# SSD, MLP and HGRN layers over a shared residual, with final norm

A Trainium2 kernel in Tile, and a series of changes to it. Each change is traced through the code, then its result is given.

The kernel keeps a 1024-wide residual for 544 tokens in the SBUF tile `xa` and updates it through `ssd`, `mlp`, `hgrn` and `finish`. Weights arrive by DMA in units of 1024 columns, and operands are split into float32r high and low parts for the Tensor Engine. Side work is written as Python generators, which `background` puts on two queues and `tick` advances, so their pacing sets the order in which instructions are written. In `hgrn`, `levels` builds each head's attention blocks in `att`, `values` transposes the values, and `states` updates the recurrent states and forms the normalised output. The framework tracks every tile's reads and writes, adds the semaphores from them, and frees a slot after the tile's last access.

## The inputs

The reference program's inputs, by name, type and shape:

~~~text
x_prompt: float32 [1, 512, 1024]
x_sample: float32 [8, 4, 1024]
state_ssd_conv: float32 [1, 8, 3, 3072]
state_ssd_ssm: float32 [1, 8, 32, 64, 128]
state_hgrn: float32 [1, 8, 8, 128, 128]
norm_mix_w: float32 [2, 1024]
norm_mlp_w: float32 [2, 1024]
norm_f_w: float32 [1024]
ssd_w_in: float32 [1, 1024, 5152]
ssd_conv_w: float32 [1, 4, 3072]
ssd_conv_b: float32 [1, 3072]
ssd_dt_bias: float32 [1, 32]
ssd_a_log: float32 [1, 32]
ssd_d: float32 [1, 32]
ssd_norm_w: float32 [1, 2048]
ssd_w_out: float32 [1, 2048, 1024]
hgrn_w_in: float32 [1, 1024, 4096]
hgrn_lb_raw: float32 [1, 1024]
hgrn_norm_w: float32 [1, 1024]
hgrn_w_out: float32 [1, 1024, 1024]
mlp_w_up: float32 [2, 1024, 4096]
mlp_w_down: float32 [2, 4096, 1024]
~~~

## The kernel

This version passes the check below. Parts that the changes do not touch are left out, as marked.

~~~python
import dataclasses
from contextlib import ExitStack
import numpy as np
import concourse.bass as bass
import concourse.tile as tile
from concourse import mybir
from concourse._compat import with_exitstack
F32 = mybir.dt.float32
F32R = mybir.dt.float32r
I32 = mybir.dt.int32
AF = mybir.ActivationFunctionType
ALU = mybir.AluOpType
ADD, SUB, MUL, MAX, MIN = ALU.add, ALU.subtract, ALU.mult, ALU.max, ALU.min
P = 128
D = 1024
KT = D // P
NP_ = 512
NS = 32
T = NP_ + NS
HF = T // 2
SEQS = 8
EPS = 1e-5
G = 4
def _order(text):
    seen, found = {}, []
    for x in text.split():
        n, x = (int(x[0]), x[1:]) if x[0].isdigit() else (1, x)
        for _ in range(n):
            j = seen.get(x, 0)
            seen[x] = j + 1
            found.append((x[0], int(x[1]), j))
    return found
ORDER = _order("4z0 6i0 6i1 4z1 3i2 o0 i2 o0 i2 o0 i2 o0 2i3 o1 i3 o1 i3 o1 i3 o1 i3 4z2 4z3 4o2 4o3")
PACE = (1.1, 0.9, 1.4, 0.8)
PACE_LEVELS, PACE_STATES = 1.8, 1.6
U_SSD_IN = 0
U_SSD_OUT = U_SSD_IN + 40
U_MLP = U_SSD_OUT + 16
U_HGRN_IN = U_MLP + 64
U_HGRN_OUT = U_HGRN_IN + 32
U_MLP2 = U_HGRN_OUT + 8
N_UNITS = U_MLP2 + 64
SLOTS = (("p1", 0), ("p2", 1), ("n6", 3), ("q7", 4), ("n5", 6), ("p3", 9), ("q4", 12))
MLP_GROUPS = 4
# ... lines 45 to 48 left out
    def slots():
        found = sorted((7 * i + t, name, u) for i, u in enumerate(pairs) for name, t in SLOTS)
        return [x[1:] for x in found]
# ... lines 52 to 67 left out
V_CONVB = 40
V_CONVW = 64
V_D = 160
V_SSDN = 176
V_HGRNN = 192
V_LB = 200
N_VEC = 208
@with_exitstack
def trunk(ctx: ExitStack, tc: tile.TileContext, io):
    nc = tc.nc
    PS = bass.MemoryType.PSUM
    const = ctx.enter_context(tc.tile_pool(name="const", bufs=1))
    pers = ctx.enter_context(tc.tile_pool(name="pers", bufs=1))
    wraw = ctx.enter_context(tc.tile_pool(name="wraw", bufs=3))
    wcv = ctx.enter_context(tc.tile_pool(name="wcv", bufs=4))
    psb = ctx.enter_context(tc.tile_pool(name="psb", bufs=2, space=PS))
    psm = ctx.enter_context(tc.tile_pool(name="psm", bufs=4, space=PS))
    dram = ctx.enter_context(tc.tile_pool(name="dram", bufs=1, space=bass.MemoryType.DRAM))
    xa = pers.tile([P, KT, T], F32, name="x")
    x = [xa[:, k] for k in range(KT)]
    vec = const.tile([P, N_VEC], F32, name="vec")
    ident = const.tile([P, P], F32, name="ident")
    ones = const.tile([P, 2], F32, name="ones")
    nc.vector.memset(ones, 1.0)
    warm = const.tile([P, 2], F32, name="warm")
    nc.scalar.activation(warm, ones, AF.Exp)
    nc.scalar.dma_start(vec, io["vec"])
    first = [wraw.tile([P, 1024], F32, tag="raw", name=f"raw{i}") for i in range(2)]
    for u, c, k in ((0, 0, 0), (0, 512, 1), (1, 0, 2), (1, 512, 4), (None, 0, 6)):
        if u is not None:
            nc.sync.dma_start(first[u][:, c : c + 512], io["W"][u][:, c : c + 512])
        k1 = k + 1 if k < 2 else k + 2
        nc.sync.dma_start(xa[:, k:k1], io["xT"][:, k:k1])
    ssq = const.tile([P, T], F32, name="ssq")
    nc.gpsimd.memset(ssq, 0.0)
    nt = ctx.enter_context(tc.tile_pool(name="nt", bufs=2))
    cold = psm.tile([P, 512], F32, tag="mx", name="cold")
# ... lines 105 to 134 left out
    def load_next():
        kind, u = loads[state["load"]]
        state["load"] += 1
        if kind == "u":
            raw = wraw.tile([P, 1024], F32, tag="raw", name=f"raw{u}")
            nc.sync.dma_start(raw, io["W"][u])
        elif kind == "a22":
            raw = mp["w"].tile([P, 512], F32, tag="a22", bufs=1, name=f"a22_{u}")
            nc.sync.dma_start(raw, io["W"][u + 1][:, 512:])
        else:
            raw = mp["w"].tile([P, 1024], F32, tag="v", bufs=2, name=f"v{u}")
# ... lines 146 to 152 left out
    def pinned(ins):
        tc.keep_in_program_order(ins)
    def split(raw, hi, lo, eng=None):
        nc.scalar.copy(hi, raw)
        (eng or nc.vector).tensor_tensor(lo, raw, hi.bitcast(F32), SUB)
# ... lines 158 to 187 left out
    def halves(tag, u):
        return [wcv.tile([P, 512], F32R, tag=tag, name=f"{tag}{u}_{a}") for a in range(2)]
    def added(u):
        return 3 < u < U_MLP and u % 3 == 0
    def added_low(u):
        raw = loaded["u", u]
        lo = sp["w"].tile([P, 1024], F32R, tag="wlo", bufs=1, name=f"wlo{u}")
        nc.scalar.activation(lo, raw, AF.Copy, scale=-1.0)
        lows[u] = [lo[:, :512], lo[:, 512:]]
        for a in range(2):
            nc.gpsimd.dma_start(lows[u][a], io["W"][u][:, 512 * a : 512 * a + 512], accum_op=ADD)
    def form(name, u):
        a1 = loaded["u", u]
        v = loaded.get(("v", u))
        if name == "n6":
            s2 = mp["w"].tile([P, 512], F32, tag="s2", bufs=1, name=f"s2_{u}")
# ... lines 204 to 212 left out
        hi = wcv.tile([P, 512], F32R, tag="whi", name=f"fh{u}_{name}")
        lo = wcv.tile([P, 512], F32R, tag="wlo", name=f"fl{u}_{name}")
        split(raw, hi, lo)
        return [hi], [lo]
    def halves_of(job):
        return 2 if job[0][0] == "u" else 1
    def ahead():
        while state["conv"] < len(jobs) and state["live"] + halves_of(jobs[state["conv"]]) <= 4:
            state["live"] += halves_of(jobs[state["conv"]])
            conv_unit()
    def take(key):
        i = place[key]
        if mp:
            ahead()
            assert state["conv"] > i
        else:
            while state["conv"] <= min(i + 1, len(jobs) - 1) and jobs[state["conv"]][0][0] == "u":
                conv_unit()
        return ready.pop(key)
    def unit(u):
        return take(("u", u))
    queues = [[], []]
    def tick():
        for q in queues:
            if q:
                q[0][1] -= 1
                while q and q[0][1] <= 0:
                    step(q)
    def step(q):
        try:
            q[0][1] += next(q[0][0])
        except StopIteration:
            left = q.pop(0)[1]
            if q:
                q[0][1] += left
    def background(gen, name, after=None, q=0, wait=1.0):
        i = len(queues[q])
        if after is not None:
            i = max([k + 1 for k, e in enumerate(queues[q]) if e[2] == after], default=0)
        queues[q].insert(i, [gen, wait if i == 0 else 0.0, name])
    def drain(name):
        for q in queues:
            while any(e[2] == name for e in q):
                step(q)
    def block(w, c):
        return w[c // 512][:, c % 512 : c % 512 + P]
# ... lines 259 to 274 left out
    def acc_tile(name):
        return psb.tile([P, 2, 512], F32, tag="acc", name=name)
    def mx(name):
        return psm.tile([P, 512], F32, tag="mx", name=name)
    def v3(t):
        return t.rearrange("p (a b) -> p a b", a=2)
    def newton(ms, n, at=None):
        p = ms.shape[0]
        if at is None:
            r, t, m = (nt.tile([P, n], F32, tag=f"nw{c}", name=f"nw{c}")[:p] for c in "rtm")
        else:
            r, t, m = at
        nc.vector.tensor_scalar(r.bitcast(I32), ms.bitcast(I32), -0.5, 1597463007.0, MUL, ADD)
        nc.vector.tensor_scalar(m, ms, -0.5, None, MUL)
        for _ in range(3):
            nc.vector.tensor_tensor(t, r, r, MUL)
            nc.vector.tensor_tensor(t, t, m, MUL)
            nc.vector.scalar_tensor_tensor(r, t, 1.5, r, ADD, MUL)
        return r
    def column_sums(ps, parts, n):
        for i, t in enumerate(parts):
            for j in range(4):
                nc.tensor.matmul(
                    ps[32 * j : 32 * j + 32, :n], ones[:, 0:1].to_broadcast([P, 32]), t[:, j * n : (j + 1) * n],
                    start=(i == 0), stop=(i == len(parts) - 1), tile_position=(0, 32 * j),
                )
    def spread(pss, r, n):
        for e in range(2):
            for a in range(2):
                rows = slice(64 * a, 64 * a + 64)
                c = 64 * a + 32 * e
                nc.tensor.matmul(
                    pss[a][:, e * n : (e + 1) * n], ident[rows, c : c + 1].to_broadcast([64, P]), r[rows],
                    start=True, stop=True, tile_position=(64 * a, 0),
                )
    def rstd_steps(scale, name, res, where, wait):
# ... lines 311 to 313 left out
        rb = where.tile([P, T], F32, tag="rb", bufs=1, name=f"{name}_rb")
# ... lines 315 to 323 left out
    def scaled_split(t, col, hi, lo):
        nc.scalar.activation(hi, t, AF.Copy, scale=col)
        nc.vector.scalar_tensor_tensor(lo, t, col, hi.bitcast(F32), MUL, SUB)
    def add_squares(t, first, name):
        if first:
            nc.scalar.activation(ssq[:, :T], t, AF.Square)
        else:
            sq = nt.tile([P, 571], F32, tag="t", name=name)[:, :T]
            nc.scalar.activation(sq, t, AF.Square)
            nc.vector.tensor_tensor(ssq[:, :T], ssq[:, :T], sq, ADD)
    uops = [None] * KT
    def new_uops(k, name):
        uops[k] = [pers.tile([P, T], F32R, tag=f"u{c}{k}", name=f"u{c}{k}_{name}") for c in "hl"]
        return uops[k]
    def pre_norm(v0):
        def tile_done(k):
            scaled_split(x[k], vec[:, v0 + k : v0 + k + 1], *new_uops(k, v0))
            add_squares(x[k], k == 0, f"sq{v0}_{k}")
        return tile_done
    xw = []
    def weighted(k):
        xw.append(pers.tile([P, T], F32, tag=f"uh{k}", name=f"xw{k}"))
        return xw[k]
    def last_norm(k):
        nc.scalar.activation(weighted(k), x[k], AF.Copy, scale=vec[:, V_NF + k : V_NF + k + 1])
        add_squares(x[k], k == 0, f"sqf_{k}")
    def add_to_x(m, ps, then):
        with tc.high_priority():
            nc.vector.tensor_tensor(v3(x[m]), ps[:, :, :HF], v3(x[m]), ADD)
        if then is not None:
            then(m)
    def ssd(then):
        es = ExitStack()
        cp = es.enter_context(tc.tile_pool(name="s_const", bufs=1, reuse_waits="tile"))
        pool = es.enter_context(tc.tile_pool(name="s_pool", bufs=1, reuse_waits="tile"))
        p2 = es.enter_context(tc.tile_pool(name="s_p2", bufs=2, reuse_waits="tile"))
        sp["w"] = pool
        wdt = pool.tile([P, KT, NS], F32, tag="bt", name="wdt")
        nc.scalar.dma_start(wdt, io["w_dt"])
        cmask = cp.tile([P, P], F32, name="cmask")
        nc.sync.dma_start(cmask, io["cmask"])
        smask = cp.tile([NS, NS], F32, name="smask")
        nc.sync.dma_start(smask, io["smask"])
        cm = cp.tile([P, SEQS * NS + NS], F32, name="cm")
        nc.gpsimd.memset(cm, 0.0)
        seqrow = cp.tile([P, SEQS], F32, name="seqrow")
        nc.sync.dma_start(seqrow, io["seqrow"])
        sel = cp.tile([P, NS], F32, name="sel")
        nc.sync.dma_start(sel, io["sel"])
        csts = {}
        def conv_state(g):
            csts[g] = cst = cp.tile([P, 6, SEQS, 3], F32, tag="cst", bufs=2, name=f"cst{g}")
            for a, b, n in ((0, 4 * g, 4), (4, 16 + g, 1), (5, 20 + g, 1)):
                nc.sync.dma_start(cst[:, a : a + n], io["conv_in"][:, b : b + n])
        conv_state(0)
        vh = cp.tile([P, V_D - V_CONVB], F32, name="vh")
        nc.vector.tensor_scalar(vh, vec[:, V_CONVB:V_D], 0.5, None, MUL)
        nwh = cp.tile([P, 16], F32, name="nwh")
# ... lines 382 to 384 left out
        xh = [pool.tile([P, 4, T], F32R, tag="y", bufs=2, name=f"xh{i}") for i in range(2)]
        xops = []
        for k in range(KT):
            lo = pool if k < 4 else p2
            lo = lo.tile([P, T], F32R, tag=f"yh{k}" if k < 4 else ("BT", "CT")[k % 2], name=f"xl{k}")
# ... lines 390 to 392 left out
        for k in range(KT):
            sq = pool.tile([P, T], F32, tag="st" if k % 2 else "xs", bufs=6 if k % 2 else 5, name=f"sn_sq{k}")
# ... lines 395 to 406 left out
        def conv_tile(u, ct, cst, dst, rep):
# ... lines 408 to 410 left out
            pre = p2.tile([P, 571], F32, tag="pre", name=f"pre{ct}")
# ... lines 412 to 419 left out
            acc_ = pool.tile([P, 571], F32, tag="cacc", name=f"cacc{ct}")
# ... lines 421 to 425 left out
            th_ = nt.tile([P, 571], F32, tag="t", name=f"th{ct}")
# ... lines 427 to 435 left out
        def zs_tile(u, g=0, j=0):
            if g == G - 1 and j < 3:
                if j < 2:
                    return p2.tile([P, T], F32, tag="pre", name=f"zs{u}")
                return pool.tile([P, T], F32, tag="cacc", name=f"zs{u}")
            return pool.tile([P, T], F32, tag="zs", bufs=5, name=f"zs{u}")
        def z_product(u, ops=uops):
            w = unit(u)
            ps = acc_tile(f"ps{u}")
            products(ps, w, ops, True, True)
            return ps
        def silu2(u, zs, z):
            th = nt.tile([P, 571], F32, tag="t", name=f"thz{u}")[:, :T]
            nc.scalar.activation(v3(th), z, AF.Tanh, scale=0.5)
            nc.vector.scalar_tensor_tensor(v3(zs), v3(th), 1.0, z, ADD, MUL)
# ... lines 451 to 476 left out
        def normed():
            for k in range(KT):
                t = pool.tile([P, T], F32, tag="st", bufs=6, name=f"xn{k}")
                nc.vector.scalar_tensor_tensor(t, x[k], vec[:, V_NMIX0 + k : V_NMIX0 + k + 1], rb, MUL, MUL)
                split(t, *new_uops(k, "s"))
                yield 0.8
        rb = None
        def scan(g, BT, CT, xs, par):
# ... lines 485 to 490 left out
            hT = pool.tile([P, 512], F32, tag="hT", name=f"hT{g}")
            def rows(c):
                w = pool.tile([P, 8, P], F32, tag="st", bufs=6, name=f"w{g}_{c}")
                nc.gpsimd.dma_start(w, cum_d[hs, c * P : (c + 1) * P].partition_broadcast(P))
                ws_.append(w)
            def weights(c):
                w = ws_[c]
                if c > 0:
                    E = es_[c] = pool.tile([P, 512], F32, tag="E", bufs=2, name=f"E{g}_{c}").rearrange("p (j t) -> p j t", t=P)
# ... lines 500 to 509 left out
            def tokens(c):
# ... lines 511 to 513 left out
                xd = pool.tile([P, 8, 64], F32, tag="xd", bufs=2, name=f"xd{g}_{c}")
# ... lines 515 to 517 left out
                xt = pool.tile([P, 8, 64], F32, tag="xt", bufs=2, name=f"xt{g}_{c}")
# ... lines 519 to 540 left out
            def before(c):
                cs = slice(c * P, (c + 1) * P)
                E = es_.pop(c)
                pi = mx(f"pi{g}_{c}")
                for j in range(4):
                    nc.tensor.matmul(pi[:, j * P : (j + 1) * P], hT[:, j * P : (j + 1) * P], CT[:, cs], start=True, stop=True)
                nc.vector.tensor_tensor(E, pi.rearrange("p (j t) -> p j t", t=P), E, MUL)
                nc.vector.tensor_tensor(y[:, :, cs], y[:, :, cs], E, ADD)
            def states():
                q = len(sts)
                st = pool.tile([P, 2, 512], F32, tag="st", bufs=6, name=f"st{g}_{q}")
                nc.sync.dma_start(st, io["ssm_in"][g][:, 2 * q : 2 * q + 2])
                sts.append(st)
            def weighted(c):
                nc.vector.tensor_tensor(ws_[c], ws_[c], cb[:, c : c + 1, :].to_broadcast([P, 8, P]), MUL)
# ... lines 556 to 562 left out
            y = yr[g] = pool.tile([P, 4, T], F32, tag="y", bufs=2, name=f"y{g}")
# ... lines 564 to 574 left out
            bt = pool.tile([P, 4, P], F32, tag="bt", name=f"bt{g}")
            with tc.high_priority():
                nc.scalar.copy(bt.rearrange("p a b -> p (a b)"), pbt)
            cb = pool.tile([P, 512], F32, tag="cb", name=f"cb{g}").rearrange("p (a b) -> p a b", b=P)
# ... lines 579 to 614 left out
            xd = pool.tile([P, 8, 64], F32, tag="xd", bufs=2, name=f"xds{g}")
# ... lines 616 to 618 left out
            xt = pool.tile([P, 8, 64], F32, tag="xt", bufs=2, name=f"xts{g}")
# ... lines 620 to 622 left out
            xq = pool.tile([P, 512], F32R, tag="cb", name=f"xq{g}").rearrange("p (h q) -> p h q", q=64)
# ... lines 624 to 631 left out
            bq = pool.tile([P, P], F32R, tag="bq", name=f"bq{g}")
            nc.scalar.copy(bq, pbs[:, :P])
            nc.vector.tensor_tensor(bq[64:], pbs[64:, :P], bq[64:].bitcast(F32), SUB)
            cbs = pool.tile([NS, NS], F32, tag="cbs", name=f"cbs{g}")
            nc.vector.tensor_tensor(cbs, pbs[:NS, P : P + NS], smask, MUL)
            ws = pool.tile([P, 512], F32, tag="E", bufs=2, name=f"ws{g}")[:NS, :256].rearrange("p (h t) -> p h t", t=NS)
# ... lines 638 to 644 left out
            bm = pool.tile([P, SEQS, P], F32R, tag="st", bufs=6, name=f"bm{g}")
# ... lines 646 to 658 left out
            ysc = pool.tile([P, 8, 64], F32, tag="E", bufs=2, name=f"ysc{g}")
# ... lines 660 to 689 left out
        def gated_norm(g, zs, ops):
# ... lines 691 to 701 left out
            yl = pool.tile([P, 4, T], F32R, tag="y", bufs=2, name=f"yl{g}")
            for j in range(4):
                yh = pool.tile([P, T], F32R, tag=f"yh{j}", name=f"yh{g}_{j}")
# ... lines 705 to 710 left out
        def dt_product():
            wd = pool.tile([P, KT, NS], F32, tag="E", bufs=2, name="wd")
# ... lines 713 to 725 left out
            pdx = pool.tile([P, 640], F32, tag="xs", bufs=5, name="pdx")
# ... lines 727 to 731 left out
        def dt_steps(pdx):
            tmp = pool.tile([P, 5, 160], F32, tag="st", bufs=6, name="dt_tmp")
            dcon = pool.tile([P, 448], F32, tag="st", bufs=6, name="dt_const")
# ... lines 735 to 741 left out
            def ch(t):
                return t.rearrange("p (c h) -> p c h", h=NS)
# ... lines 744 to 759 left out
            tok = cp.tile([P, 2, 5, NS], F32, name="tok")
# ... lines 761 to 765 left out
            md = pool.tile([NS, SEQS, NS], F32, tag="st", bufs=6, name="dt_md")
# ... lines 767 to 781 left out
            cumx = pool.tile([NS, T], F32, tag="xs", bufs=5, name="cumx")
            nc.scalar.copy(cumx[:, :NP_], pt[:NS])
            nc.scalar.copy(cumx[:, NP_:], pe[:NS, 256:288])
            cum_d = dram.tile([NS, T], F32, name="cum_d")
            nc.sync.dma_start(cum_d, cumx)
            nc.scalar.copy(tok[:, 1].rearrange("p c h -> p (c h)"), pc[:, :160])
            ttok = cp.tile([P, 5, NS], F32, name="ttok")
            nc.vector.tensor_tensor(ttok, ch(pc[:, 160:320]), tok[:, 1], SUB)
            dec = cp.tile([P, NS, 12], F32, name="dec")
# ... lines 791 to 794 left out
            etok = cp.tile([P, NS], F32, name="etok")
# ... lines 796 to 798 left out
        def input_unit(u, g, j):
            if j == 0 and g < G - 1:
                conv_state(g + 1)
            if j < 4:
                t = pool.tile([P, 640], F32, tag="xs", bufs=5, name=f"xs{g}_{j}")
            else:
                t = p2.tile([P, 640 if j == 4 else T], F32, tag="BC"[j - 4] + "T", name=f"BC{g}_{j}")
# ... lines 806 to 810 left out
        def gate_unit(u, g, j):
            zs = zs_tile(u, g, j)
            z = z_product(u)
            with tc.high_priority():
                silu2(u, zs, z[:, :, :HF])
            zss[g].append(zs)
            if j == 3:
                both(g)
        def both(g):
            if len(xbc[g]) == 6 and len(zss[g]) == 4:
                background(gated_norm(g, zss[g], ops[g]), f"gate{g}", f"scan{g}")
        def out_unit(u, g, j):
            if j == 0:
                drain(f"gate{g}")
            w = unit(u)
            for i in range(2):
                ps = acc_tile(f"po{g}_{j}_{i}")
                products(ps, w, ops[g], True, True, i * P, 2 * P)
                add_to_x(2 * j + i, ps, then if g == G - 1 else None)
# ... lines 830 to 842 left out
    def mlp(name, plan, v0, then, last=False):
        es = ExitStack()
        pool = es.enter_context(tc.tile_pool(name=f"{name}_pool", bufs=4, reuse_waits="tile"))
        gp = es.enter_context(tc.tile_pool(name=f"{name}_g", bufs=8, reuse_waits="tile"))
        ws = es.enter_context(ExitStack())
        tp = ws.enter_context(tc.tile_pool(name=f"{name}_t", bufs=8, reuse_waits="tile"))
        mp["w"] = ws.enter_context(tc.tile_pool(name=f"{name}_w", bufs=2, reuse_waits="tile"))
# ... lines 850 to 855 left out
        def operands():
            yield from rstd_steps(1.0 / D, name, res, nt, wait=3)
            yield 3
            for k in range(4):
                n = []
                for j in (k, k + 4):
                    n.append(pool.tile([P, T], F32, tag="a", name=f"{name}_n{j}"))
                    nc.vector.scalar_tensor_tensor(n[-1], x[j], vec[:, v0 + j : v0 + j + 1], res[0], MUL, MUL)
                b11, b12, b21, b22 = n[0][:, :HF], n[0][:, HF:], n[1][:, :HF], n[1][:, HF:]
                bo = [gp.tile([P, HF], F32R, tag=f"b1{c}{k}", bufs=1, name=f"{name}_b1{c}{k}") for c in "hl"]
# ... lines 866 to 868 left out
                bo = [gp.tile([P, T], F32R, tag=f"b2{c}{k}", bufs=1, name=f"{name}_b2{c}{k}") for c in "hl"]
# ... lines 870 to 873 left out
                t12, t34 = (tp.tile([P, T], F32, tag=f"t{c}", name=f"{name}_t{c}{k}") for c in "hl")
# ... lines 875 to 882 left out
        def split_sums():
            for k, t, (n1, n2) in sorted(sums, key=lambda e: e[0]):
                bo = [pers.tile([P, T], F32R, tag=f"u{c}{k}", name=f"{name}_t{c}{k}") for c in "hl"]
                split(t, *bo)
                fops[n1, k % 4] = [t[:, :HF] for t in bo]
                fops[n2, k % 4] = [t[:, HF:] for t in bo]
                yield 0.5
            for i in (4, 6):
                square_forms(first + i, squares[i], squares[i + 1])
                yield 1
        background(operands(), name, wait=3)
        def up(u):
            w = unit(u)
            ps = acc_tile(f"pm{u}")
            products(ps, w, uops, True, True, run=8 if u in by_load else 0)
            return ps
        def g_tiles(u, a):
            nc.scalar.activation(a, a, AF.Square)
            gh = gp.tile([P, T], F32R, tag="gh", name=f"gh{u}")
            gl = gp.tile([P, T], F32R, tag="gl", name=f"gl{u}")
            split(a, gh, gl)
            g[u] = (gh, gl)
        def squared_relu(u, ps):
            a = pool.tile([P, T], F32, tag="a", name=f"a{u}")
            nc.vector.scalar_tensor_tensor(v3(a), ps[:, :, :HF], 0.0, v3(res[0]), MAX, MUL)
            g_tiles(u, a)
            i = u - first
            squares[i] = a
            if i in (1, 3):
                square_forms(u - 1, squares.pop(i - 1), squares.pop(i))
        banks = {}
        squares = {}
        def square_forms(u, a0, a1):
# ... lines 916 to 925 left out
            for i, (t, n1, n2) in enumerate(((a1, "q4", "n6"), (a0, "n5", "q7"))):
                th, tl = (tp.tile([P, T], F32R, tag=f"t{c}", name=f"{name}_g{c}{u}_{i}") for c in "hl")
# ... lines 928 to 930 left out
        def release(n):
            state["live"] -= n
        def seventh(name_, u):
# ... lines 934 to 953 left out
            if keep:
                with tc.high_priority():
                    d[keep] = pool.tile([P, HF], F32, tag=keep, bufs=1 + (keep == "sv"), name=f"{keep}_{u}")
                    nc.scalar.copy(d[keep], ps)
            if down:
                m = r - 8
                x1, x2 = ([x[i][:, :HF], x[i][:, HF:]] for i in (m, m + 1))
                at = {"p1": x1[0], "p2": x1[0], "p3": x1[1], "n6": x2[0], "q4": x2[0], "n5": x2[1], "q7": x2[1]}[name_]
                if keep:
                    nc.vector.tensor_tensor(at, at, d[keep], ADD if name_ == "p1" else SUB)
                else:
                    with tc.high_priority():
# ... lines 966 to 969 left out
            with tc.high_priority():
                if name_ in ("p1", "n6"):
                    d[name_] = pool.tile([P, T], F32, tag="a", name=f"a{u}_{name_}")
                if name_ == "p2":
                    nc.vector.tensor_tensor(d["p1"][:, :HF], ps, d["s1"], ADD)
                if name_ == "n5":
                    nc.vector.tensor_tensor(d["n6"][:, HF:], d["c"], d["sw"], SUB)
                if name_ == "q4":
                    nc.vector.tensor_tensor(d["n6"][:, :HF], ps, d["sv"], SUB)
                if name_ == "p3":
                    nc.scalar.activation(d["p1"][:, HF:], ps, AF.Relu)
# ... lines 981 to 991 left out
        for x_ in plan:
            if x_[0] == "u":
# ... lines 994 to 997 left out
                release(2)
                if len(held) == 2 or res:
                    if not res:
                        while not res:
# ... lines 1002 to 1031 left out
    def hgrn(then):
        es = ExitStack()
        cp = es.enter_context(tc.tile_pool(name="h_const", bufs=1, reuse_waits="tile"))
        pool = es.enter_context(tc.tile_pool(name="h_pool", bufs=2, reuse_waits="tile"))
        lmask = cp.tile([P, 5, NS], F32, name="lmask")
        nc.sync.dma_start(lmask, io["lmask"])
        idm = cp.tile([P, NS], F32, name="idm")
        nc.sync.dma_start(idm, io["sel"])
        slmask = cp.tile([NS, 3, NS], F32, name="slmask")
        nc.sync.dma_start(slmask, io["slmask"])
        qm = cp.tile([P, SEQS * NS], F32, name="h_qm")
        nc.gpsimd.memset(qm, 0.0)
        att = cp.tile([P, 4, P], F32, name="h_att")
        nc.gpsimd.memset(att, 0.0)
        seqrow = cp.tile([P, SEQS], F32, name="h_seqrow")
        nc.sync.dma_start(seqrow, io["seqrow"])
        sel = cp.tile([P, NS], F32, name="h_sel")
        nc.sync.dma_start(sel, io["sel"])
        raw = vec[:, V_LB : V_LB + 8]
        mx_ = cp.tile([P, 8], F32, name="lb_max")
        nc.vector.tensor_tensor(mx_, raw, raw, MAX)
        p = cp.tile([P, 8], F32, name="lb_p")
        nc.vector.tensor_tensor(p, raw, mx_, SUB)
        nc.scalar.activation(p, p, AF.Exp)
        den = cp.tile([P, 8], F32, name="lb_den")
        nc.vector.reciprocal(den, p)
        nc.vector.tensor_tensor(p, p, den, MUL)
        lb = cp.tile([P, 8], F32, name="lb")
        nc.vector.tensor_tensor(lb, p, p, SUB)
        lbf = cp.tile([P, 8], F32, name="lbf")
        nc.vector.tensor_scalar(lbf, lb, 1e-20, None, MAX)
        mhalf = cp.tile([P, 5], F32, name="h_half")
        nc.gpsimd.memset(mhalf, -0.5)
        olb = cp.tile([P, 8], F32, name="olb")
        nc.vector.tensor_scalar(olb, lb, -1.0, 1.0, MUL, ADD)
        res = []
        background(rstd_steps(1.0 / D, "hn", res, nt, wait=3), "hn", wait=3)
        def product(u):
            w = unit(u)
            ps = acc_tile(f"ps{u}")
            products(ps, w, uops, True, True)
            return ps
        def project(u, name, ps=None):
            ps = product(u) if ps is None else ps
            t = pool.tile([P, T], F32, tag="ev", bufs=3, name=f"{name}{u}")
            nc.vector.tensor_tensor(v3(t), ps[:, :, :HF], v3(res[0]), MUL)
            return t
        def steps(ap, *dims):
            return dataclasses.replace(ap, ap=(ap.ap[0], *dims))
        def levels(h, QQ, K, f, d):
            q, Q = QQ[:, 0], QQ[:, 1]
            ac = pool.tile([P, 4, NS], F32, tag="ac", name=f"ac{h}")
            sats = pool.tile([NS, 3, NS], F32, tag="sats", name=f"sats{h}")
            Tt = f
            s = 1
            lev = 0
            while s < P:
                pa = mx(f"pa{h}_{s}")
                if s < 32:
                    n = 2 if s == 1 else 1
                    pv4 = pa[:, : 4 * n * NS].rearrange("p (c n i) -> p c n i", n=n, i=NS)
                    for c in range(4):
                        for b in range(4):
                            bs = slice(c * P + b * NS, c * P + (b + 1) * NS)
                            nc.tensor.matmul(
                                pv4[b * NS : (b + 1) * NS, c], K[:, bs], QQ[:, 2 - n :, bs], start=True, stop=True,
                                tile_position=(0, b * NS),
                            )
                    if s <= 2:
                        o = 0 if s == 1 else 2
                        pss = pa[:NS, 256 : 256 + n * NS]
                        nc.tensor.matmul(pss, K[:, sc], QQ[:, 2 - n :, sc], start=True, stop=True)
                        nc.vector.tensor_tensor(
                            sats[:, o : o + n], pss.rearrange("p (a b) -> p a b", b=NS), slmask[:, o : o + n], MUL
                        )
                    if s == 1:
                        nc.vector.tensor_tensor(ac, pv4[:, :, 0], idm.unsqueeze(1).to_broadcast([P, 4, NS]), MUL)
                    nc.vector.copy_predicated(ac, lmask[:, lev : lev + 1].bitcast(I32).to_broadcast([P, 4, NS]), pv4[:, :, n - 1])
                    lev += 1
                else:
                    for c in range(4):
                        for b in range(0, P, 2 * s):
                            o = c * P + b
                            nc.tensor.matmul(
                                pa[b : b + s, c * s : (c + 1) * s], K[:, o : o + s], Q[:, o + s : o + 2 * s],
                                start=True, stop=True, tile_position=(0, b),
                            )
                    for b in range(0, P, 2 * s):
                        nc.scalar.copy(att[b : b + s, :, b + s : b + 2 * s], pa[b : b + s, : 4 * s].rearrange("p (c i) -> p c i", i=s))
                w = T if s <= 2 else NP_
                n = w // (2 * s)
                tv = Tt[:, : 2 * n].rearrange("p (b e) -> p b e", e=2)
                both = steps(Q[:, s : s + 1], (T - s, 2), (2 * s, n), (1, s))
                nc.vector.tensor_tensor(both, both, steps(Tt[:, :1], (1, 2), (2, n), (0, s)), MUL)
                Tn = pool.tile([P, n], F32, tag=f"T{s}", name=f"T{h}_{s}")
                nc.vector.tensor_tensor(Tn.unsqueeze(2), tv[:, :, 0:1], tv[:, :, 1:2], MUL)
                if s == 16:
                    for b in range(0, P, NS):
                        nc.scalar.copy(att[b : b + NS, :, b : b + NS], ac[b : b + NS])
                if s == 2:
                    d["Ts"] = Tn[:, NP_ // 4 : T // 4]
                    nc.gpsimd.tensor_copy(
                        K[:, T:640].rearrange("p (a b) -> p a b", b=NS), K[:, sc].unsqueeze(1).to_broadcast([P, 3, NS])
                    )
                    nc.vector.tensor_tensor(sats[:, 0], sats[:, 0], sats[:, 1], ADD)
                    nc.vector.tensor_tensor(sats[:, 0], sats[:, 0], sats[:, 2], ADD)
                Tt = Tn
                s *= 2
                yield PACE_LEVELS
                if s == 16 and h < 7 or s == 8 and h == 7:
                    assert "vz" in d
                    values(h, d)
                    yield PACE_LEVELS
            d.update(Tt=Tt, sats=sats, QQ=QQ, K=K)
            background(states(h, d), f"hs{h}", q=1)
        def values(h, d):
            vz = d["vz"]
            pv = mx(f"pv{h}")
            for c in range(4):
                cs = slice(c * P, (c + 1) * P)
                nc.tensor.transpose(pv[:, cs], vz[:, cs], ident)
            vt = pool.tile([P, 4, P], F32, tag="vt", name=f"vt{h}")
            nc.scalar.copy(vt.rearrange("p a b -> p (a b)"), pv)
            vr = pool.tile([P, P], F32, tag="vr", name=f"vr{h}")
            nc.gpsimd.tensor_copy(
                vr.rearrange("p (a b) -> p a b", b=NS), vz[:, NP_:T].unsqueeze(1).to_broadcast([P, 4, NS])
            )
            pvs = mx(f"pvs{h}")
            nc.tensor.transpose(pvs[:, :P], vr, ident)
            vs = pool.tile([P, P], F32, tag="vs", name=f"vs{h}")
            nc.scalar.copy(vs, pvs[:, :P])
            vq = pool.tile([P, P], F32, tag="vq", name=f"vq{h}")
            vh_ = pool.tile([P, P], F32R, tag="vh", name=f"vh{h}")
            nc.scalar.copy(vh_, vs)
            nc.scalar.copy(vq, vh_.bitcast(F32))
            for r in (32, 96):
                rs = slice(r, r + 32)
                nc.vector.tensor_tensor(vq[rs], vs[rs], vq[rs], SUB)
            d.update(vt=vt, vs=vs, vq=vq)
        def states(h, d):
            vt, vs, vq, Tt, Ts, sats, K = (d[i] for i in ("vt", "vs", "vq", "Tt", "Ts", "sats", "K"))
            Q = d["QQ"][:, 1]
            st = pool.tile([P, SEQS, P], F32, tag="hst", name=f"hst{h}")
            nc.sync.dma_start(st, io["hgrn_in"][h])
            pk = mx(f"pk{h}")
            for c in range(4):
                cs = slice(c * P, (c + 1) * P)
                nc.tensor.transpose(pk[:, cs], K[:, cs], ident)
            kt = pool.tile([P, 4, P], F32, tag="kt", name=f"kt{h}")
            nc.scalar.copy(kt.rearrange("p a b -> p (a b)"), pk)
            nc.vector.tensor_copy(steps(qm[:, :1], (36, SEQS), (1, 4)), steps(Q[:, NP_ : NP_ + 1], (4, SEQS), (1, 4)))
            vm = pool.tile([P, SEQS, P], F32R, tag="vm", bufs=1, name=f"vm{h}")
            nc.vector.tensor_tensor(
                vm, vq.unsqueeze(1).to_broadcast([P, SEQS, P]), seqrow.unsqueeze(2).to_broadcast([P, SEQS, P]), MUL
            )
            yield PACE_STATES
            pS = mx(f"pS{h}")
            for c in range(4):
                nc.tensor.matmul(pS[:, c * P : (c + 1) * P], kt[:, c], vt[:, c], start=True, stop=True)
            S = pool.tile([P, 4, P], F32, tag="S", name=f"S{h}")
            nc.scalar.copy(S[:, 0], pS[:, :P])
            for c in range(1, 4):
                nc.vector.scalar_tensor_tensor(S[:, c], S[:, c - 1], Tt[:, c : c + 1], pS[:, c * P : (c + 1) * P], MUL, ADD)
            nc.sync.dma_start(io["hgrn_p"][h], S[:, 3])
            yield 0.5 * PACE_STATES
            pz = mx(f"pz{h}")
            for s in range(SEQS):
                c = s % 4
                nc.tensor.matmul(
                    pz[32 * c : 32 * c + 32, :P], qm[:, s * NS : (s + 1) * NS], st[:, s], start=(s < 4), stop=(s >= 4), tile_position=(0, 32 * c)
                )
            nc.tensor.transpose(pz[:, P : 2 * P], K[:, NP_:], ident)
            zi = pool.tile([P, P], F32, tag="zi", name=f"zi{h}")
            nc.scalar.copy(zi, pz[:, :P])
            kq = pool.tile([P, P], F32R, tag="kq", name=f"kq{h}")
            nc.scalar.copy(kq, pz[:, P : 2 * P])
            nc.vector.tensor_tensor(kq[64:], pz[64:, P : 2 * P], kq[64:].bitcast(F32), SUB)
            yield 0.5 * PACE_STATES
            po = mx(f"po{h}")
            for c in range(4):
                cs = slice(c * P, (c + 1) * P)
                nc.tensor.matmul(po[:, cs], att[:, c], vt[:, c], start=True, stop=(c == 0))
                if c > 0:
                    nc.tensor.matmul(po[:, cs], Q[:, cs], S[:, c - 1], start=False, stop=True)
            pzs = mx(f"pzs{h}")
            nc.tensor.matmul(pzs[:NS, :P], sel, zi, start=True, stop=False)
            nc.tensor.matmul(pzs[:NS, :P], sats[:, 0], vs[:NS], start=False, stop=True)
            o2 = pool.tile([P, 5, P], F32, tag="o2", name=f"o2{h}")
            nc.gpsimd.memset(o2[:, 4], 0.0)
            ms = pool.tile([P, 5], F32, tag="oms", name=f"oms{h}")
            nc.gpsimd.memset(ms, 1.0)
            for c in range(4):
                nc.scalar.activation(o2[:, c], po[:, c * P : (c + 1) * P], AF.Square, accum_out=ms[:, c : c + 1])
            nc.scalar.activation(o2[:NS, 4], pzs[:NS, :P], AF.Square, accum_out=ms[:NS, 4:5])
            nc.gpsimd.tensor_scalar(ms, ms, 1.0 / P, EPS, MUL, ADD)
            r = pool.tile([P, 5], F32, tag="or", name=f"or{h}")
            nc.gpsimd.tensor_tensor(r, ms, mhalf, ALU.pow)
            yield PACE_STATES
            for i in range(2):
                pn = mx(f"pn{h}_{i}")
                nc.tensor.matmul(pn, kq, vm[:, 4 * i : 4 * i + 4].rearrange("p s v -> p (s v)"), start=True, stop=True)
                for j in range(4):
                    s = 4 * i + j
                    nc.vector.scalar_tensor_tensor(st[:, s], st[:, s], Ts[:, s : s + 1], pn[:, j * P : (j + 1) * P], MUL, ADD)
                if i == 0:
                    nc.vector.tensor_tensor(
                        o2[:, :4], po.rearrange("p (a b) -> p a b", b=P), r[:, :4].unsqueeze(2).to_broadcast([P, 4, P]), MUL
                    )
                    nc.vector.tensor_scalar(o2[:NS, 4], pzs[:NS, :P], r[:NS, 4:5], None, MUL)
                yield PACE_STATES
            nc.sync.dma_start(io["hgrn_s"][h], st)
            yield PACE_STATES
            pt = mx(f"pt{h}")
            pts = mx(f"pts{h}")
            for c in range(4):
                nc.tensor.transpose(pt[:, c * P : (c + 1) * P], o2[:, c], ident)
            nc.tensor.transpose(pts[:, :NS], o2[:NS, 4], ident[:NS, :NS])
            g = d["g"]
            wcol = vec[:, V_HGRNN + h : V_HGRNN + h + 1]
            nc.vector.scalar_tensor_tensor(g[:, :NP_], pt, wcol, g[:, :NP_], MUL, MUL)
            nc.vector.scalar_tensor_tensor(g[:, NP_:], pts[:, :NS], wcol, g[:, NP_:], MUL, MUL)
            split(g, *ops[h])
            yield PACE_STATES
        def head(u, h):
            hc = slice(h, h + 1)
            pq, pf = None, None
            if h == 0:
# ... lines 1259 to 1261 left out
            qk = pool.tile([P, 2 * T + 640], F32, tag="q", name=f"q{h}")
            QQ, K = qk[:, : 2 * T].rearrange("p (a b) -> p a b", a=2), qk[:, 2 * T :]
            q, Q = QQ[:, 0], QQ[:, 1]
            nc.scalar.activation(q, qz, AF.Sigmoid)
            nc.vector.tensor_tensor(q, qz, q, MUL)
            fz = project(u + 1, "fz", pf)
            f = pool.tile([P, T], F32, tag="f", name=f"f{h}")
            nf = pool.tile([P, T], F32, tag="nf", name=f"nf{h}")
            nc.scalar.activation(f, fz, AF.Sigmoid)
            nc.scalar.activation(f, f, AF.Identity, scale=olb[:, hc], bias=lbf[:, hc])
            nc.scalar.activation(nf, fz, AF.Sigmoid, scale=-1.0)
            nc.scalar.activation(K[:, :T], nf, AF.Copy, scale=olb[:, hc])
            nc.vector.tensor_tensor(Q, q, f, MUL)
            d = {}
            background(levels(h, QQ, K, f, d), f"hl{h}", wait=2.5)
            d["vz"] = project(u + 2, "vz")
            gz = project(u + 3, "gz")
            g = pool.tile([P, T], F32, tag="g", name=f"g{h}")
            nc.scalar.activation(g, gz, AF.Sigmoid)
            nc.vector.tensor_tensor(g, gz, g, MUL)
            d["g"] = g
        sc = slice(NP_, T)
        u = U_HGRN_IN
        ops = [[pool.tile([P, T], F32R, tag=f"o{c}{h}", bufs=1, name=f"o{c}{h}") for c in "hl"] for h in range(8)]
# ... lines 1286 to 1299 left out
    def finish(w, ops, pss):
        es = ExitStack()
        pool = es.enter_context(tc.tile_pool(name="f_pool", bufs=2, reuse_waits="tile"))
        ms2 = (KT - 2, KT - 1)
        for h in range(2):
            hs = slice(h * HF, (h + 1) * HF)
            sqs = []
            for m, (hi, lo), ps in zip(ms2, w, pss):
# ... lines 1308 to 1312 left out
                sq = pool.tile([P, HF], F32, tag=f"sq{m}", name=f"sq{m}_{h}")
                nc.vector.tensor_tensor(x[m][:, hs], ps[:, h, :HF], x[m][:, hs], ADD)
                nc.scalar.activation(sq, x[m][:, hs], AF.Square)
                if h == 0:
                    weighted(m)
# ... lines 1318 to 1324 left out
            rb = pool.tile([P, HF], F32, tag="rb", name=f"fn_rb{h}")
            r, t, m_, ms = (rb[:, i * n : (i + 1) * n] for i in range(4))
            nc.vector.tensor_scalar(ms, pc[:, :n], 1.0 / D, EPS, MUL, ADD)
            newton(ms, n, (r, t, m_))
            pr = mx(f"fn_pr{h}")
            for j in range(4):
                nc.tensor.matmul(
                    pr[:, j * n : (j + 1) * n], ident[:, 32 * j : 32 * j + 1].to_broadcast([P, P]), r, start=True, stop=True
                )
            nc.scalar.copy(rb, pr[:, :HF])
            y = pool.tile([P, KT, HF], F32, tag="y", name=f"y{h}")
            for k in (0, 5, 1, 6, 2, 7, 3, 4):
# ... lines 1337 to 1339 left out
                else:
                    nc.gpsimd.tensor_tensor(y[:, k], xk, rb, MUL)
            for i, (k0, k1) in enumerate(((0, 2), (5, 7), (2, 5), (7, 8))):
                (nc.scalar if k0 >= 5 else nc.sync).dma_start(io["yT"][k0:k1, :, hs].rearrange("k p t -> p k t"), y[:, k0:k1])
        es.close()
    ssd(pre_norm(V_NMLP0))
# ... lines 1346 to 1348 left out
_OUT = {
    "yT": (KT, P, T),
    "conv_out": (24, P, 59),
    "ssm_p": (G, P, 512),
    "ssm_s": (G, P, SEQS, 512),
    "hgrn_p": (8, P, P),
    "hgrn_s": (8, P, SEQS, P),
}
def _constants():
    i = np.arange(P)
    c = {}
    c["ident"] = np.eye(P, dtype=np.float32)
    c["cmask"] = (i[None, :] >= i[:, None]).astype(np.float32)
    j = np.arange(NS)
    same = (j[:, None] // 4) == (j[None, :] // 4)
    c["smask"] = (same & (j[None, :] >= j[:, None])).astype(np.float32)
    c["seqcol"] = np.ascontiguousarray(
        np.broadcast_to((j[None, :] // 4 == np.arange(SEQS)[:, None]).astype(np.float32), (P, SEQS, NS))
    )
    c["seqrow"] = ((i[:, None] % NS) // 4 == np.arange(SEQS)[None, :]).astype(np.float32)
    c["sel"] = (i[:, None] % NS == j[None, :]).astype(np.float32)
    c["seqs"] = np.ascontiguousarray(np.concatenate([np.tile(c["smask"], (1, 4)), np.tile(same.astype(np.float32), (1, 4))], axis=1))
# ... lines 1371 to 1375 left out
    c["lmask"] = np.ascontiguousarray(np.tile(lv, (4, 1, 1)))
# ... lines 1377 to 1386 left out
    def up(w):
        return w.reshape(KT, P, -1, P).transpose(2, 1, 0, 3).reshape(-1, P, 1024)
    def out4(w):
        return w.reshape(4, P, 4, 256).transpose(2, 1, 0, 3).reshape(4, P, 1024)
    def down(w):
        return w.reshape(KT, P, KT, P).transpose(2, 1, 0, 3).reshape(8, P, 1024)
# ... lines 1393 to 1404 left out
    def mlp(l, last):
        w1, w2 = up(f["mlp_w_up"][l]), f["mlp_w_down"][l]
        ts = []
        for q in range(MLP_GROUPS):
            d = down(w2[1024 * q : 1024 * (q + 1)]).copy()
            ms = slice(2, KT - 2 if last and q == MLP_GROUPS - 1 else KT)
            d[ms] = d[ms].reshape(-1, P, KT // 2, 2, P).transpose(0, 1, 3, 2, 4).reshape(-1, P, 1024)
            ts += [w1[8 * q : 8 * q + 8], d]
        return ts
# ... lines 1414 to 1421 left out
    def cols(v):
        return v.reshape(-1, P).T
# ... lines 1424 to 1442 left out
def _build(arrays):
    import concourse.bacc as bacc
    nc = bacc.Bacc("TRN2", target_bir_lowering=False, num_devices=1)
    io = {n: nc.dram_tensor(f"in_{n}", v.shape, mybir.dt.from_np(v.dtype), kind="ExternalInput").ap() for n, v in arrays.items()}
    for n, s in _OUT.items():
        io[n] = nc.dram_tensor(f"out_{n}", s, F32, kind="ExternalOutput").ap()
    with tile.TileContext(nc) as tc:
        trunk(tc, io)
    return nc
# ... lines 1452 to 1471 left out
~~~

## The check

Each version is built for the chip and then run in the instruction-level simulator with its race detector on. The run must end, and the outputs must be finite and agree with the reference within bounds. A version can fail by a data race (a PSUM bank conflict among them), a semaphore race, a deadlock, NaN or inf, wrong values, a read of memory that it has not written, or a refusal by the build. The simulator fills memory that was never written with NaN and refuses most reads of bytes that still belong to an earlier tile. Tile gives a tile its slot at its first write; tiles of one tag take their slots in the order in which the code first writes them, while other ready work may be reordered; a deadlock over slots is found when the kernel is built.

## Change 1, to the kernel above

This one passes the check and is taken as given; a later change starts from it.

~~~diff
--- before.py
+++ after.py
@@ -1142,7 +1142,7 @@
                     assert "vz" in d
                     values(h, d)
                     yield PACE_LEVELS
-            d.update(Tt=Tt, sats=sats, QQ=QQ, K=K)
+            d.update(Tt=Tt, att=att, sats=sats, QQ=QQ, K=K)
             background(states(h, d), f"hs{h}", q=1)
         def values(h, d):
             vz = d["vz"]
@@ -1169,7 +1169,7 @@
                 nc.vector.tensor_tensor(vq[rs], vs[rs], vq[rs], SUB)
             d.update(vt=vt, vs=vs, vq=vq)
         def states(h, d):
-            vt, vs, vq, Tt, Ts, sats, K = (d[i] for i in ("vt", "vs", "vq", "Tt", "Ts", "sats", "K"))
+            vt, vs, vq, Tt, Ts, att, sats, K = (d[i] for i in ("vt", "vs", "vq", "Tt", "Ts", "att", "sats", "K"))
             Q = d["QQ"][:, 1]
             st = pool.tile([P, SEQS, P], F32, tag="hst", name=f"hst{h}")
             nc.sync.dma_start(st, io["hgrn_in"][h])
~~~

## Change 2, on top of change 1

~~~diff
--- before.py
+++ after.py
@@ -1,4 +1,3 @@
-import dataclasses
 from contextlib import ExitStack
 import numpy as np
 import concourse.bass as bass
@@ -1035,14 +1034,14 @@
         pool = es.enter_context(tc.tile_pool(name="h_pool", bufs=2, reuse_waits="tile"))
         lmask = cp.tile([P, 5, NS], F32, name="lmask")
         nc.sync.dma_start(lmask, io["lmask"])
+        bmask = cp.tile([P, 4, NS], F32, name="bmask")
+        nc.sync.dma_start(bmask, io["bmask"])
         idm = cp.tile([P, NS], F32, name="idm")
         nc.sync.dma_start(idm, io["sel"])
         slmask = cp.tile([NS, 3, NS], F32, name="slmask")
         nc.sync.dma_start(slmask, io["slmask"])
-        qm = cp.tile([P, SEQS * NS], F32, name="h_qm")
-        nc.gpsimd.memset(qm, 0.0)
-        att = cp.tile([P, 4, P], F32, name="h_att")
-        nc.gpsimd.memset(att, 0.0)
+        seqcol = cp.tile([P, SEQS, NS], F32, name="h_seqcol")
+        nc.sync.dma_start(seqcol, io["seqcol"])
         seqrow = cp.tile([P, SEQS], F32, name="h_seqrow")
         nc.sync.dma_start(seqrow, io["seqrow"])
         sel = cp.tile([P, NS], F32, name="h_sel")
@@ -1060,8 +1059,6 @@
         nc.vector.tensor_tensor(lb, p, p, SUB)
         lbf = cp.tile([P, 8], F32, name="lbf")
         nc.vector.tensor_scalar(lbf, lb, 1e-20, None, MAX)
-        mhalf = cp.tile([P, 5], F32, name="h_half")
-        nc.gpsimd.memset(mhalf, -0.5)
         olb = cp.tile([P, 8], F32, name="olb")
         nc.vector.tensor_scalar(olb, lb, -1.0, 1.0, MUL, ADD)
         res = []
@@ -1076,11 +1073,10 @@
             t = pool.tile([P, T], F32, tag="ev", bufs=3, name=f"{name}{u}")
             nc.vector.tensor_tensor(v3(t), ps[:, :, :HF], v3(res[0]), MUL)
             return t
-        def steps(ap, *dims):
-            return dataclasses.replace(ap, ap=(ap.ap[0], *dims))
         def levels(h, QQ, K, f, d):
             q, Q = QQ[:, 0], QQ[:, 1]
             ac = pool.tile([P, 4, NS], F32, tag="ac", name=f"ac{h}")
+            att = pool.tile([P, 4, P], F32, tag="att", name=f"att{h}")
             sats = pool.tile([NS, 3, NS], F32, tag="sats", name=f"sats{h}")
             Tt = f
             s = 1
@@ -1121,8 +1117,10 @@
                 w = T if s <= 2 else NP_
                 n = w // (2 * s)
                 tv = Tt[:, : 2 * n].rearrange("p (b e) -> p b e", e=2)
-                both = steps(Q[:, s : s + 1], (T - s, 2), (2 * s, n), (1, s))
-                nc.vector.tensor_tensor(both, both, steps(Tt[:, :1], (1, 2), (2, n), (0, s)), MUL)
+                qv = Q[:, :w].rearrange("p (b e t) -> p b e t", e=2, t=s)
+                kv = K[:, :w].rearrange("p (b e t) -> p b e t", e=2, t=s)
+                nc.vector.tensor_tensor(qv[:, :, 1], qv[:, :, 1], tv[:, :, 0:1].to_broadcast([P, n, s]), MUL)
+                nc.vector.tensor_tensor(kv[:, :, 0], kv[:, :, 0], tv[:, :, 1:2].to_broadcast([P, n, s]), MUL)
                 Tn = pool.tile([P, n], F32, tag=f"T{s}", name=f"T{h}_{s}")
                 nc.vector.tensor_tensor(Tn.unsqueeze(2), tv[:, :, 0:1], tv[:, :, 1:2], MUL)
                 if s == 16:
@@ -1179,7 +1177,8 @@
                 nc.tensor.transpose(pk[:, cs], K[:, cs], ident)
             kt = pool.tile([P, 4, P], F32, tag="kt", name=f"kt{h}")
             nc.scalar.copy(kt.rearrange("p a b -> p (a b)"), pk)
-            nc.vector.tensor_copy(steps(qm[:, :1], (36, SEQS), (1, 4)), steps(Q[:, NP_ : NP_ + 1], (4, SEQS), (1, 4)))
+            qm = pool.tile([P, SEQS, NS], F32, tag="qm", name=f"qm{h}")
+            nc.vector.tensor_tensor(qm, Q[:, sc].unsqueeze(1).to_broadcast([P, SEQS, NS]), seqcol, MUL)
             vm = pool.tile([P, SEQS, P], F32R, tag="vm", bufs=1, name=f"vm{h}")
             nc.vector.tensor_tensor(
                 vm, vq.unsqueeze(1).to_broadcast([P, SEQS, P]), seqrow.unsqueeze(2).to_broadcast([P, SEQS, P]), MUL
@@ -1198,7 +1197,7 @@
             for s in range(SEQS):
                 c = s % 4
                 nc.tensor.matmul(
-                    pz[32 * c : 32 * c + 32, :P], qm[:, s * NS : (s + 1) * NS], st[:, s], start=(s < 4), stop=(s >= 4), tile_position=(0, 32 * c)
+                    pz[32 * c : 32 * c + 32, :P], qm[:, s], st[:, s], start=(s < 4), stop=(s >= 4), tile_position=(0, 32 * c)
                 )
             nc.tensor.transpose(pz[:, P : 2 * P], K[:, NP_:], ident)
             zi = pool.tile([P, P], F32, tag="zi", name=f"zi{h}")
@@ -1218,14 +1217,16 @@
             nc.tensor.matmul(pzs[:NS, :P], sats[:, 0], vs[:NS], start=False, stop=True)
             o2 = pool.tile([P, 5, P], F32, tag="o2", name=f"o2{h}")
             nc.gpsimd.memset(o2[:, 4], 0.0)
+            nc.scalar.activation(o2[:, :4].rearrange("p a b -> p (a b)"), po, AF.Square)
+            nc.scalar.activation(o2[:NS, 4], pzs[:NS, :P], AF.Square)
             ms = pool.tile([P, 5], F32, tag="oms", name=f"oms{h}")
-            nc.gpsimd.memset(ms, 1.0)
-            for c in range(4):
-                nc.scalar.activation(o2[:, c], po[:, c * P : (c + 1) * P], AF.Square, accum_out=ms[:, c : c + 1])
-            nc.scalar.activation(o2[:NS, 4], pzs[:NS, :P], AF.Square, accum_out=ms[:NS, 4:5])
-            nc.gpsimd.tensor_scalar(ms, ms, 1.0 / P, EPS, MUL, ADD)
-            r = pool.tile([P, 5], F32, tag="or", name=f"or{h}")
-            nc.gpsimd.tensor_tensor(r, ms, mhalf, ALU.pow)
+            nc.vector.tensor_reduce(ms, o2, mybir.AxisListType.X, ADD)
+            nc.vector.tensor_scalar(ms, ms, 1.0 / P, EPS, MUL, ADD)
+            r = newton(ms, 5)
+            nc.vector.tensor_tensor(
+                o2[:, :4], po.rearrange("p (a b) -> p a b", b=P), r[:, :4].unsqueeze(2).to_broadcast([P, 4, P]), MUL
+            )
+            nc.vector.tensor_scalar(o2[:NS, 4], pzs[:NS, :P], r[:NS, 4:5], None, MUL)
             yield PACE_STATES
             for i in range(2):
                 pn = mx(f"pn{h}_{i}")
@@ -1233,11 +1234,6 @@
                 for j in range(4):
                     s = 4 * i + j
                     nc.vector.scalar_tensor_tensor(st[:, s], st[:, s], Ts[:, s : s + 1], pn[:, j * P : (j + 1) * P], MUL, ADD)
-                if i == 0:
-                    nc.vector.tensor_tensor(
-                        o2[:, :4], po.rearrange("p (a b) -> p a b", b=P), r[:, :4].unsqueeze(2).to_broadcast([P, 4, P]), MUL
-                    )
-                    nc.vector.tensor_scalar(o2[:NS, 4], pzs[:NS, :P], r[:NS, 4:5], None, MUL)
                 yield PACE_STATES
             nc.sync.dma_start(io["hgrn_s"][h], st)
             yield PACE_STATES
~~~

The change gives each head its own `att` and `qm` tiles, splits the joint `both` multiply into `qv` and `kv` multiplies, and computes `r` with `newton`. Two things are to be checked: whether every element of `att[:, c]` that the `po` matmuls read has been written in that head's tile, and whether the `qv` and `kv` multiplies cover the same elements with the same factors as `both`.

`att = pool.tile([P, 4, P], F32, tag="att", name=f"att{h}")` now stands in `levels`, and the diff deletes `nc.gpsimd.memset(att, 0.0)`. Per chunk, `att` is a 4 by 4 grid of 32 by 32 blocks. At s = 16 the scalar copies fill the four diagonal blocks. At s = 32, `att[b : b + s, :, b + s : b + 2 * s]` fills two more, for b = 0 and 64; at s = 64 it fills four, rows 0-63 by columns 64-127. That makes 10 of 16 blocks. The six below the diagonal have no writer.

In head 0, `nc.tensor.matmul(po[:, cs], att[:, c], vt[:, c], start=True, stop=(c == 0))` reads all 128 rows and columns. Already at c = 0 it takes rows 32-127 of columns 0-31, bytes that this tile never wrote. On a chip those leftovers would enter `po`.

`both` covered Q[2sb+s+t] with factor Tt[2b], and K[2sb+t] with Tt[2b+1]. `qv[:, :, 1]` with `tv[:, :, 0:1]`, and `kv[:, :, 0]` with `tv[:, :, 1:2]`, name the same pairs. That place holds; the unwritten `att` blocks break the version.

Verdict: it reads memory that it has not written, or goes out of bounds.

Result: the version read memory that it had not written, or went out of bounds.

~~~text
RuntimeError: Attempt to read data for sbuf tensor att0_10830 (id: 1524) accessed memory that's potentially conflicting with
  - m0_b1h3_6155 (line 864, id: 739)
~~~

## Change 3, to the kernel above

~~~diff
--- before.py
+++ after.py
@@ -1041,10 +1041,10 @@
         nc.sync.dma_start(slmask, io["slmask"])
         qm = cp.tile([P, SEQS * NS], F32, name="h_qm")
         nc.gpsimd.memset(qm, 0.0)
+        km = cp.tile([P, SEQS * NS], F32, name="h_km")
+        nc.gpsimd.memset(km, 0.0)
         att = cp.tile([P, 4, P], F32, name="h_att")
         nc.gpsimd.memset(att, 0.0)
-        seqrow = cp.tile([P, SEQS], F32, name="h_seqrow")
-        nc.sync.dma_start(seqrow, io["seqrow"])
         sel = cp.tile([P, NS], F32, name="h_sel")
         nc.sync.dma_start(sel, io["sel"])
         raw = vec[:, V_LB : V_LB + 8]
@@ -1130,9 +1130,7 @@
                         nc.scalar.copy(att[b : b + NS, :, b : b + NS], ac[b : b + NS])
                 if s == 2:
                     d["Ts"] = Tn[:, NP_ // 4 : T // 4]
-                    nc.gpsimd.tensor_copy(
-                        K[:, T:640].rearrange("p (a b) -> p a b", b=NS), K[:, sc].unsqueeze(1).to_broadcast([P, 3, NS])
-                    )
+                    nc.gpsimd.tensor_copy(steps(km[:, :1], (36, SEQS), (1, 4)), steps(K[:, NP_ : NP_ + 1], (4, SEQS), (1, 4)))
                     nc.vector.tensor_tensor(sats[:, 0], sats[:, 0], sats[:, 1], ADD)
                     nc.vector.tensor_tensor(sats[:, 0], sats[:, 0], sats[:, 2], ADD)
                 Tt = Tn
@@ -1160,16 +1158,9 @@
             nc.tensor.transpose(pvs[:, :P], vr, ident)
             vs = pool.tile([P, P], F32, tag="vs", name=f"vs{h}")
             nc.scalar.copy(vs, pvs[:, :P])
-            vq = pool.tile([P, P], F32, tag="vq", name=f"vq{h}")
-            vh_ = pool.tile([P, P], F32R, tag="vh", name=f"vh{h}")
-            nc.scalar.copy(vh_, vs)
-            nc.scalar.copy(vq, vh_.bitcast(F32))
-            for r in (32, 96):
-                rs = slice(r, r + 32)
-                nc.vector.tensor_tensor(vq[rs], vs[rs], vq[rs], SUB)
-            d.update(vt=vt, vs=vs, vq=vq)
+            d.update(vt=vt, vs=vs)
         def states(h, d):
-            vt, vs, vq, Tt, Ts, sats, K = (d[i] for i in ("vt", "vs", "vq", "Tt", "Ts", "sats", "K"))
+            vt, vs, Tt, Ts, sats, K = (d[i] for i in ("vt", "vs", "Tt", "Ts", "sats", "K"))
             Q = d["QQ"][:, 1]
             st = pool.tile([P, SEQS, P], F32, tag="hst", name=f"hst{h}")
             nc.sync.dma_start(st, io["hgrn_in"][h])
@@ -1180,10 +1171,6 @@
             kt = pool.tile([P, 4, P], F32, tag="kt", name=f"kt{h}")
             nc.scalar.copy(kt.rearrange("p a b -> p (a b)"), pk)
             nc.vector.tensor_copy(steps(qm[:, :1], (36, SEQS), (1, 4)), steps(Q[:, NP_ : NP_ + 1], (4, SEQS), (1, 4)))
-            vm = pool.tile([P, SEQS, P], F32R, tag="vm", bufs=1, name=f"vm{h}")
-            nc.vector.tensor_tensor(
-                vm, vq.unsqueeze(1).to_broadcast([P, SEQS, P]), seqrow.unsqueeze(2).to_broadcast([P, SEQS, P]), MUL
-            )
             yield PACE_STATES
             pS = mx(f"pS{h}")
             for c in range(4):
@@ -1200,12 +1187,12 @@
                 nc.tensor.matmul(
                     pz[32 * c : 32 * c + 32, :P], qm[:, s * NS : (s + 1) * NS], st[:, s], start=(s < 4), stop=(s >= 4), tile_position=(0, 32 * c)
                 )
-            nc.tensor.transpose(pz[:, P : 2 * P], K[:, NP_:], ident)
+            for i in range(2):
+                nc.tensor.transpose(pz[:, (i + 1) * P : (i + 2) * P], km[:, i * P : (i + 1) * P], ident)
             zi = pool.tile([P, P], F32, tag="zi", name=f"zi{h}")
             nc.scalar.copy(zi, pz[:, :P])
-            kq = pool.tile([P, P], F32R, tag="kq", name=f"kq{h}")
-            nc.scalar.copy(kq, pz[:, P : 2 * P])
-            nc.vector.tensor_tensor(kq[64:], pz[64:, P : 2 * P], kq[64:].bitcast(F32), SUB)
+            kq = pool.tile([P, 2 * P], F32, tag="kq", name=f"kq{h}")
+            nc.scalar.copy(kq, pz[:, P : 3 * P])
             yield 0.5 * PACE_STATES
             po = mx(f"po{h}")
             for c in range(4):
@@ -1229,7 +1216,12 @@
             yield PACE_STATES
             for i in range(2):
                 pn = mx(f"pn{h}_{i}")
-                nc.tensor.matmul(pn, kq, vm[:, 4 * i : 4 * i + 4].rearrange("p s v -> p (s v)"), start=True, stop=True)
+                for j in range(4):
+                    rs = slice(32 * j, 32 * j + 32)
+                    nc.tensor.matmul(
+                        pn[:, j * P : (j + 1) * P], kq[rs, i * P : (i + 1) * P], vs[rs], start=True, stop=True,
+                        tile_position=(32 * j, 0),
+                    )
                 for j in range(4):
                     s = 4 * i + j
                     nc.vector.scalar_tensor_tensor(st[:, s], st[:, s], Ts[:, s : s + 1], pn[:, j * P : (j + 1) * P], MUL, ADD)
@@ -1259,8 +1251,8 @@
                 pq, pf = product(u), product(u + 1)
                 drain("hn")
             qz = project(u, "qz", pq)
-            qk = pool.tile([P, 2 * T + 640], F32, tag="q", name=f"q{h}")
-            QQ, K = qk[:, : 2 * T].rearrange("p (a b) -> p a b", a=2), qk[:, 2 * T :]
+            qk = pool.tile([P, 3, T], F32, tag="q", name=f"q{h}")
+            QQ, K = qk[:, :2], qk[:, 2]
             q, Q = QQ[:, 0], QQ[:, 1]
             nc.scalar.activation(q, qz, AF.Sigmoid)
             nc.vector.tensor_tensor(q, qz, q, MUL)
@@ -1270,7 +1262,7 @@
             nc.scalar.activation(f, fz, AF.Sigmoid)
             nc.scalar.activation(f, f, AF.Identity, scale=olb[:, hc], bias=lbf[:, hc])
             nc.scalar.activation(nf, fz, AF.Sigmoid, scale=-1.0)
-            nc.scalar.activation(K[:, :T], nf, AF.Copy, scale=olb[:, hc])
+            nc.scalar.activation(K, nf, AF.Copy, scale=olb[:, hc])
             nc.vector.tensor_tensor(Q, q, f, MUL)
             d = {}
             background(levels(h, QQ, K, f, d), f"hl{h}", wait=2.5)
~~~

The change replaces the masked `vm` product by a shared tile `km`, filled in `levels`, whose transposes give `kq` for four 32-row matmuls per `pn`. Two things are to be checked: whether each head's transposes in `states` read `km` before `levels` of the next head overwrites it, and whether the four row-tiled matmuls may write their column ranges of one `pn` bank as issued.

`km` is a single 128 by 256 tile in the pool `cp`. The copy in `levels` writes it and the two transposes in `states` read it, so their accesses are ordered as the code wrote them. Whose columns a transpose finds depends on how `tick` paces the two queues. That does not decide here, because head 0's `states` breaks below whatever `km` holds.

`pn = mx(f"pn{h}_{i}")` is 128 by 512 fp32, 2 KiB per partition, which is one bank. For j = 0 to 3 the matmul takes `kq[rs, i * P : (i + 1) * P]` and `vs[rs]` from partitions 32j to 32j+31, with `tile_position=(32 * j, 0),`, and writes 128 columns on all 128 partitions. Four row tiles thus write all four quadrants of one bank, and nothing but their order in the Tensor Engine's queue stands between them.

The Trainium skill, "PSUM — Partial Sum Buffer", states that different row tiles cannot access one bank at the same time, that software must order them, and that two such writes to one bank quadrant raise the collision error at four or more fp32 columns per matmul. The rule names the bank, so disjoint columns do not help. Here each writes 128. The matmuls j = 0 and j = 1 of the first `pn` already race.

Verdict: it fails with a data race.

Result: the version failed with a data race.

~~~text
PsumBankConflict: PSUM bank conflict (core 0): PE WRITE(pn0_0_11424) and the earlier PE WRITE(pn0_0_11424) both use PSUM bank 7, partitions 0-31, and nothing orders them: the earlier instruction is PE instruction #6523 and engine PE is only synchronized with PE instructions through #6473. PSUM collision: two Tensor Engine matmuls from different row tiles (stationary operands at SBUF partitions 0 and 32, tiling mode 32x128) write the same PSUM bank quadrant (partitions 0-127 and 0-127) without ordering. The PE array runs different row tiles of one tiling mode concurrently; on trn2 this is NRT error 1004 (PSUM_COLLISION) at 4 or more fp32 columns per matmul and silently wrong sums at 1-2 columns. Order the two with a semaphore wait, or put them on different banks. (neuron-cc's scheduler fences such pairs, in a pass concourse does not run; Tile serializes the accesses to each PSUM bank.)
[cut]
~~~

## Change 4, to the kernel above

~~~diff
--- before.py
+++ after.py
@@ -1218,14 +1218,16 @@
             nc.tensor.matmul(pzs[:NS, :P], sats[:, 0], vs[:NS], start=False, stop=True)
             o2 = pool.tile([P, 5, P], F32, tag="o2", name=f"o2{h}")
             nc.gpsimd.memset(o2[:, 4], 0.0)
+            nc.scalar.activation(o2[:, :4].rearrange("p a b -> p (a b)"), po, AF.Square)
+            nc.scalar.activation(o2[:NS, 4], pzs[:NS, :P], AF.Square)
             ms = pool.tile([P, 5], F32, tag="oms", name=f"oms{h}")
-            nc.gpsimd.memset(ms, 1.0)
-            for c in range(4):
-                nc.scalar.activation(o2[:, c], po[:, c * P : (c + 1) * P], AF.Square, accum_out=ms[:, c : c + 1])
-            nc.scalar.activation(o2[:NS, 4], pzs[:NS, :P], AF.Square, accum_out=ms[:NS, 4:5])
-            nc.gpsimd.tensor_scalar(ms, ms, 1.0 / P, EPS, MUL, ADD)
-            r = pool.tile([P, 5], F32, tag="or", name=f"or{h}")
-            nc.gpsimd.tensor_tensor(r, ms, mhalf, ALU.pow)
+            nc.vector.tensor_reduce(ms, o2, mybir.AxisListType.X, ADD)
+            nc.vector.tensor_scalar(ms, ms, 1.0 / P, EPS, MUL, ADD)
+            r = newton(ms, 5)
+            nc.vector.tensor_tensor(
+                o2[:, :4], po.rearrange("p (a b) -> p a b", b=P), r[:, :4].unsqueeze(2).to_broadcast([P, 4, P]), MUL
+            )
+            nc.vector.tensor_scalar(o2[:NS, 4], pzs[:NS, :P], r[:NS, 4:5], None, MUL)
             yield PACE_STATES
             for i in range(2):
                 pn = mx(f"pn{h}_{i}")
@@ -1233,11 +1235,6 @@
                 for j in range(4):
                     s = 4 * i + j
                     nc.vector.scalar_tensor_tensor(st[:, s], st[:, s], Ts[:, s : s + 1], pn[:, j * P : (j + 1) * P], MUL, ADD)
-                if i == 0:
-                    nc.vector.tensor_tensor(
-                        o2[:, :4], po.rearrange("p (a b) -> p a b", b=P), r[:, :4].unsqueeze(2).to_broadcast([P, 4, P]), MUL
-                    )
-                    nc.vector.tensor_scalar(o2[:NS, 4], pzs[:NS, :P], r[:NS, 4:5], None, MUL)
                 yield PACE_STATES
             nc.sync.dma_start(io["hgrn_s"][h], st)
             yield PACE_STATES
~~~

The change squares `po` and `pzs` without accumulator outputs, sums `o2` with `tensor_reduce`, computes `r` with `newton`, and scales `o2` before the `pn` loop. Two things are to be checked: whether all of `o2`, including rows of `o2[:, 4]` past `NS`, is written before the reduce so that `ms` is positive throughout, and whether `r` keeps its `nt` slot until both scaling instructions have read it.

`nc.gpsimd.memset(o2[:, 4], 0.0)` writes group 4 on all 128 partitions. The first new `AF.Square` writes the 512 columns of `o2[:, :4]` from `po`, whose four chunks each received a `start=True` matmul. The second overwrites rows 0-31 of group 4 from `pzs`. Together they cover all 5 × 128 columns, and `nc.vector.tensor_reduce(ms, o2, mybir.AxisListType.X, ADD)` follows in the code, so its tracked read waits for all three. The sums hold squares or zeros; after `1.0 / P, EPS` every `ms` is at least 1e-5, rows 32-127 of group 4 included.

`newton` places `r` in `nt` under tag `nwr`, with two slots. Both scaling instructions come directly after the call with no `yield` between, so no other generator can insert a `newton` call there. A slot is released only after all its tile's accessors, so a later `nwr` tile that takes this slot waits for both reads.

The scaling overwrites `o2` after the reduce and takes `po` and `pzs` themselves, not the squares. Their last reads now precede the `pn` tiles, so those two `mx` slots come free earlier in the order of the code.

Verdict: it passes the check.

Result: the version passed the check.
